# A change to a kernel

A Trainium2 kernel in raw Bass for eight cores. Each change is traced through the code before it is run; then its result is given, and at the end why.

## The inputs

From the reference program:

~~~python
D_MODEL = 1024
BATCH = 16
SEQ = 2048
DEPTH = 1
NSA_HEADS = 8
NSA_KV_HEADS = 2
NSA_GROUP = NSA_HEADS // NSA_KV_HEADS
HEAD_DIM = 64
CMP_BLOCK = 32
CMP_STRIDE = 16
CMP_HIDDEN = 256
SEL_BLOCK = 64
SEL_TOPK = 8
WINDOW = 256
WIN_QBLOCK = 128
FORCE_SCORE = 1.0e4
RET_HEADS = 4
RET_QK_DIM = 64
RET_V_DIM = 128
RET_CHUNK = 128
D_FF = 4 * D_MODEL
ROPE_THETA = 10000.0
EPS = 1e-6
NEG_INF = -1.0e30
NSA_Q_DIM = NSA_HEADS * HEAD_DIM
NSA_KV_DIM = NSA_KV_HEADS * HEAD_DIM
NSA_GATE_DIM = 3 * NSA_HEADS
RET_QK_WIDTH = RET_HEADS * RET_QK_DIM
RET_V_WIDTH = RET_HEADS * RET_V_DIM
MIX_WIDTH = NSA_Q_DIM + RET_V_WIDTH
IN_SIZES = [NSA_Q_DIM, NSA_KV_DIM, NSA_KV_DIM, NSA_KV_DIM, NSA_KV_DIM, NSA_KV_DIM, NSA_KV_DIM,
            NSA_GATE_DIM, RET_QK_WIDTH, RET_QK_WIDTH, RET_V_WIDTH, RET_V_WIDTH]
IN_WIDTH = sum(IN_SIZES)
def setup_inputs(seed: int = 0) -> dict:
    key = jax.random.key(seed)
    ks = jax.random.split(key, 16)
    nrm = lambda k, shape, s: jax.random.normal(k, shape, jnp.float32) * s
    L = DEPTH
    return {
        "x": nrm(ks[0], (BATCH, SEQ, D_MODEL), 1.0),
        "ln1_w": 1.0 + nrm(ks[1], (L, D_MODEL), 0.02),
        "w_in": nrm(ks[2], (L, D_MODEL, IN_WIDTH), D_MODEL ** -0.5),
        "q_norm_w": 1.0 + nrm(ks[3], (L, HEAD_DIM), 0.02),
        "k_norm_w": 1.0 + nrm(ks[4], (L, 3, HEAD_DIM), 0.02),
        "cmp_pe_k": nrm(ks[5], (L, CMP_BLOCK, HEAD_DIM), 0.02),
        "cmp_pe_v": nrm(ks[6], (L, CMP_BLOCK, HEAD_DIM), 0.02),
        "cmp_wk1": nrm(ks[7], (L, CMP_BLOCK * HEAD_DIM, CMP_HIDDEN), (CMP_BLOCK * HEAD_DIM) ** -0.5),
        "cmp_wk2": nrm(ks[8], (L, CMP_HIDDEN, HEAD_DIM), CMP_HIDDEN ** -0.5),
        "cmp_wv1": nrm(ks[9], (L, CMP_BLOCK * HEAD_DIM, CMP_HIDDEN), (CMP_BLOCK * HEAD_DIM) ** -0.5),
        "cmp_wv2": nrm(ks[10], (L, CMP_HIDDEN, HEAD_DIM), CMP_HIDDEN ** -0.5),
        "ret_norm_w": 1.0 + nrm(ks[11], (L, RET_HEADS, RET_V_DIM), 0.02),
        "w_out": nrm(ks[12], (L, MIX_WIDTH, D_MODEL), MIX_WIDTH ** -0.5),
        "ln2_w": 1.0 + nrm(ks[13], (L, D_MODEL), 0.02),
        "w_up": nrm(ks[14], (L, D_MODEL, D_FF), D_MODEL ** -0.5),
        "w_down": nrm(ks[15], (L, D_FF, D_MODEL), D_FF ** -0.5),
    }
~~~

## The kernel

This version passes the check below. Parts that the changes do not touch are left out, as marked.

~~~python
from contextlib import ExitStack
import numpy as np
import concourse.bass as bass
import concourse.mybir as mybir
from concourse.bass_utils import run_bass_kernel_spmd
F32 = mybir.dt.float32
BF16 = mybir.dt.bfloat16
ALU = mybir.AluOpType
AF = mybir.ActivationFunctionType
NEG = -30000.0
S = 2048
D = 1024
CH = 512
NCH_FULL = S // CH
EPS = 1e-6
def _consts():
    c = {}
    c["c_ident"] = np.eye(128, dtype=np.float32)
    R = np.zeros((64, 64), np.float32)
    for m in range(32):
        R[m, m + 32] = -1.0
        R[m + 32, m] = 1.0
    rt = np.zeros((128, 128), np.float32)
    rt[:64, :64] = R.T
    rt[64:, 64:] = R.T
    c["c_rt"] = rt
    on = np.zeros((128, 128), np.float32)
    on[:64, :64] = 1.0 / 64
    on[64:, 64:] = 1.0 / 64
    c["c_ones"] = on
    half = 32
    inv = (10000.0 ** (-np.arange(half, dtype=np.float32) / half)).astype(np.float32)
    ang = np.arange(S, dtype=np.float32)[:, None] * inv[None, :]
    cos = np.cos(ang).astype(np.float32).T
    sin = np.sin(ang).astype(np.float32).T
    c["c_cos"] = np.concatenate([cos, cos, cos, cos], 0)
    c["c_sin"] = np.concatenate([sin, sin, sin, sin], 0)
    cc = np.arange(128)[:, None]
    tt = np.arange(S)[None, :]
    c["c_cmpmask"] = np.where((16 * cc + 31 <= tt) & (cc < 127), 0.0, NEG).astype(np.float32)
    k = np.arange(128)[:, None]
    q = np.arange(128)[None, :]
    c["c_trile"] = np.where(k <= q, 0.0, NEG).astype(np.float32)
    c["c_trigt"] = np.where(k > q, 0.0, NEG).astype(np.float32)
    E = np.zeros((32, S), np.float32)
    for j in range(32):
        E[j, 64 * j:64 * j + 64] = 1.0
    c["c_E"] = E
    cs = np.arange(127) * 16
    jb = np.arange(32)
    ov = ((cs[:, None] < (jb[None, :] + 1) * 64) & (cs[:, None] + 32 > jb[None, :] * 64)).astype(np.float32)
    ovl = np.zeros((128, 33), np.float32)
    ovl[:127, :32] = ov
    ovl[:127, 32] = 1.0
    c["c_ovl"] = ovl
    t = np.arange(S)
    cur = t // 64
    forced = (jb[None, :] == 0) | (jb[None, :] == cur[:, None]) | (jb[None, :] == cur[:, None] - 1)
    valid = jb[None, :] <= cur[:, None]
    bias = np.where(forced, 1.0e4, np.where(valid, 0.0, -1.0)).astype(np.float32)
    c["c_selbias"] = np.ascontiguousarray(bias.reshape(16, 128, 32).transpose(1, 0, 2))
    H = 4
    lg = np.log(1.0 - 2.0 ** (-5.0 - np.arange(H, dtype=np.float64)))
    i = np.arange(128, dtype=np.float64)
    dm = np.zeros((128, H, 128), np.float64)
    for h in range(H):
        dm[:, h, :] = (i[None, :] >= i[:, None]) * np.exp(-lg[h] * (i[:, None] + 1.0)) / 8.0
    c["c_dmatp"] = dm.astype(np.float32)
    c["c_zeta8"] = (np.exp(lg[None, :] * (127.0 - i[:, None])) / 8.0).astype(np.float32)
    xi = np.exp(lg[:, None] * (i[None, :] + 1.0))
    xi2 = np.zeros((128, 2, 128), np.float64)
    for j in range(2):
        xi2[:64, j, :] = xi[2 * j][None, :]
        xi2[64:, j, :] = xi[2 * j + 1][None, :]
    c["c_xi"] = xi2.astype(np.float32)
    c["_gamma_c"] = [float(np.exp(lg[h] * 128.0)) for h in range(H)]
    return c
def build(NB=2, NCH=NCH_FULL, consts=None):
    nc = bass.Bass("TRN2", target_bir_lowering=False)
    gamma_c = consts["_gamma_c"]
    NT = NB * NCH
    def din(name, shape):
        return nc.dram_tensor(name, list(shape), F32, kind="ExternalInput").ap()
# ... lines 84 to 91 left out
    wv2_d = din("cmp_wv2", [256, 64])
    lnw1_d = din("ln1_t", [128, 8])
    lnw2_d = din("ln2_t", [128, 8])
    qkw_d = din("qkw_t", [128, 4])
    pek_d = din("pek_t", [128, 16])
    pev_d = din("pev_t", [128, 16])
    retw_d = din("retw", [1, 512])
    cd = {k: din(k, v.shape) for k, v in consts.items() if not k.startswith("_")}
    kept_d = nc.dram_tensor("kept", [26, 128, 4096], BF16, kind="Internal").ap()
    out_d = nc.dram_tensor("out", [NB, S, D], F32, kind="ExternalOutput").ap()
    pe, act, dve, pool, sp = nc.tensor, nc.scalar, nc.vector, nc.gpsimd, nc.sync
    with ExitStack() as es:
        def sb(name, shape, dt=F32):
            return es.enter_context(nc.sbuf_tensor("sb_" + name, list(shape), dt))[:]
        ident = sb("ident", [128, 128], BF16)
        rt = sb("rt", [128, 128], BF16)
        onesb = sb("onesb", [128, 128], BF16)
        cs = sb("cs", [128, 2, CH], F32)
        cmpmask = sb("cmpmask", [128, S], BF16)
        trile = sb("trile", [128, 128], BF16)
        trigt = sb("trigt", [128, 128], BF16)
        selbias = sb("selbias", [128, 16, 32], F32)
        dmatp = sb("dmatp", [128, 4, 128], F32)
        zeta8 = sb("zeta8", [128, 4], F32)
        xit = sb("xit", [128, 2, 128], F32)
        lnw1 = sb("lnw1", [128, 8], F32)
        lnw2 = sb("lnw2", [128, 8], F32)
        qkw = sb("qkw", [128, 4], F32)
        pek = sb("pek", [128, 16], BF16)
        pev = sb("pev", [128, 16], BF16)
        retw = sb("retw", [128, 512], F32)
        wg = sb("wg", [128, 8, 24], BF16)
        wk2 = sb("wk2", [128, 2, 64], BF16)
        wv2 = sb("wv2", [128, 2, 64], BF16)
        epsb = sb("epsb", [128, 1], F32)
        biasH = sb("biasH", [128, 4], F32)
        ksT = sb("ksT", [96, 2, S], BF16)
# ... lines 129 to 132 left out
        vcw = sb("vcw", [128, 2, 8, 34], BF16)
        kcmpT = sb("kcmpT", [96, 2, 128], BF16)
        vcmpT = sb("vcmpT", [64, 2, 128], BF16)
        vcmp_aug = sb("vcmp_aug", [128, 2, 98], BF16)
        state = sb("state", [64, 4, 128], F32)
        state_bf = sb("state_bf", [96, 4, 128], BF16)
# ... lines 139 to 141 left out
        QT = sb("QT", [96, 8, CH], BF16)
# ... lines 143 to 155 left out
        tokx = sb("tokx", [128, 2, D], BF16)
        t1y = sb("t1y", [128, 2 * CH], F32)
        t1 = [t1y[:, i * CH:(i + 1) * CH] for i in range(2)]
        ysb = [t1y[:, i * 512:(i + 1) * 512].rearrange("p (h v) -> p h v", h=4) for i in range(2)]
        t2 = [sb(f"t2_{i}", [128, CH], F32) for i in range(2)]
        PT = [sb(f"PT{i}", [128, CH], BF16) for i in range(4)]
        HT = sb("HT", [128, 2, 64], BF16)
# ... lines 163 to 167 left out
        rd = [sb(f"rd{i}", [128, 4], F32) for i in range(2)]
        rdi = [sb(f"rdi{i}", [128, 4], F32) for i in range(2)]
        ff = [sb(f"ff{i}", [128, 4], F32) for i in range(2)]
        otmp = sb("otmp", [128, 4, 64], F32)
        innb = sb("innb", [128, 4, 128], BF16)
        st6 = sb("st6", [128, 4, 6], F32)
        mv = sb("mv", [128, 4, 2], F32)
        stv = sb("stv", [128, 4], F32)
        actT = [sb(f"actT{i}", [128, 4, CH], BF16) for i in range(4)]
        relu_t = sb("relu_t", [128, CH], F32)
        WS = [sb(f"WS{i}", [128, 4096], BF16) for i in range(4)]
        bank = [es.enter_context(nc.psum_tensor(f"pb{i}", [128, 512], F32))[:] for i in range(8)]
        bankh = [b.bitcast(BF16) for b in bank]
        names = ["const_in", "const_sw", "dve_init", "ident_in", "lnw1_in", "x_in0", "x_in1", "x_in2", "x_in3", "xs_in", "x_out0", "x_out1", "x_out2", "x_out3", "cs_in",
                 "pe_ln", "pe_proj", "pe_cmp", "pe_score", "pe_pv", "pe_ret", "pe_wout", "pe_up", "pe_down",
                 "act_ln", "act_proj", "act_cmp", "act_exp", "act_mask", "act_ret", "act_mix", "act_up",
                 "dve_ln", "dve_proj", "dve_cmp", "dve_branch", "dve_topk", "dve_ret", "dve_res",
                 "ws_in0", "ws_in1", "ws_in2", "ws_in3", "kept_in0", "kept_in1", "kept_in2", "kept_in3",
                 "kept_out0", "kept_out1", "kept_out2", "kept_out3"]
        sems = {nm: es.enter_context(nc.semaphore(nm)) for nm in names}
        count = dict.fromkeys(names, 0)
        tok = {}
        def up(name, by=1):
            count[name] += by
            return sems[name], by
        def at(name):
            return sems[name], count[name]
        def ffn_keys(n):
            ups = [(n, "U", fc) for fc in range(8)]
            downs = [(n, "D", fc) for fc in range(8)]
            return ups[0:4] + downs[0:2] + ups[4:6] + downs[2:4] + ups[6:8] + downs[4:8]
        keys = []
        for n in range(NT):
            keys += [(n, k) for k in ("S0", "S4", "S1", "S2", "S3", "S5", "CK", "CV")]
            keys += ffn_keys(n - 1) if n > 0 else []
            keys += [(n, "O0"), (n, "O1")]
        keys += ffn_keys(NT - 1)
        item = {k: i for i, k in enumerate(keys)}
        place = {}
        for k in keys:
            place.setdefault(k[1:], len(place))
        fresh = [keys.index((0,) + k[1:]) == i for i, k in enumerate(keys)]
        def width(i):
            return 2048 if keys[i][1] == "S1" else 4096
        def wslot(key, pattern, **kw):
            return WS[item[key] % 4][:, 0:width(item[key])].rearrange(pattern, **kw)
        evac = [None] * 8
        BANKS = {"A": (0, 1, 2, 3), "acc": (4, 5), "down": (6, 7), "wout": (4, 5, 6, 7)}
        turn = dict.fromkeys(BANKS, 0)
        def ring(which):
            turn[which] += 1
            return BANKS[which][(turn[which] - 1) % len(BANKS[which])]
        NTASK = 11
        KEY = ["S0"] * 4 + ["S1"] + ["S2"] * 2 + ["S3"] * 4
        COL = [0, 128, 256, 384, 0, 0, 256, 0, 128, 256, 384]
        WCOL = [0] * 4 + [1, 2, 3] + [None] * 4
        def tokens(rows, odd):
            return rows.rearrange("p (b h two) -> p two h b", h=8, two=2)[:, odd]
        def rope_dst(n, i):
            t0 = (n % NCH) * CH
            if i < 4:
                return (QT[0:64, 2 * i, :], 0), (QT[0:64, 2 * i + 1, :], 64)
            if i == 4:
                return [(kcw[odd * 64:(odd + 1) * 64, g, :, 1:33], g * 64, odd) for g in range(2) for odd in range(2)]
            if i < 7:
                kt = ksT if i == 5 else kwT
                return (kt[0:64, 0, t0:t0 + CH], 0), (kt[0:64, 1, t0:t0 + CH], 64)
            r = rqxT[0:64] if i < 9 else rkT[0:64]
            j = (i - 7) % 2
            return (r[:, 2 * j, :], 0), (r[:, 2 * j + 1, :], 64)
        def attention_order(n):
            ci = n % NCH
            pieces = [("ret", n, s, p) for s in range(4) for p in range(8)][::-1]
            pend = []
            pushed = 0
            for g in range(2):
                for stage in ("c", "w", "s"):
                    kts = {"c": [0], "w": list(range(max(0, 4 * ci - 2), 4 * ci + 4)),
                           "s": list(range(4 * ci + 4))}[stage]
                    for r in range(4):
                        for kt in kts:
                            yield (stage + "_score", n, g, r, kt)
                            pend.append((stage, g, r, kt, kt == kts[0], kt == kts[-1]))
                            pushed += 1
                            final = stage == "s" and r == 3 and kt == kts[-1]
                            flush = final or (stage != "s" and r == 3 and kt == kts[-1])
                            while len(pend) > (0 if flush else 2):
                                stg, g_, r_, kt_, first, last = pend.pop(0)
                                yield (stg + "_pv", n, g_, r_, kt_, first, last)
                                if last:
                                    yield ("branch", n, g_, r_, stg)
                                    if pieces:
                                        yield pieces.pop()
                            if pushed % 3 == 0 and pieces:
                                yield pieces.pop()
                    if stage == "c":
                        yield ("topk", n, g)
                    if stage == "w":
                        yield ("maskT", n, g)
            while pieces:
                yield pieces.pop()
        def dense_order(n):
            at_chain = {}
            if n + 1 < NT:
                for t in range(4):
                    at_chain[6 + 12 * t] = [("ln", n + 1, "x", t)] + ([("xs", n + 1, t + 1)] if t < 3 else [])
                    at_chain[16 + 12 * t] = [("T", n + 1, "x", t)]
            chain = 0
            for p in range(4):
                for fc in {0: (0, 1, 2, 3), 1: (4, 5), 2: (6, 7), 3: ()}[p]:
                    for fs in range(4):
                        if n > 0:
                            yield ("up", n - 1, fc, fs), 2
                        for st in at_chain.get(chain, []):
                            yield st, 1
# ... lines 283 to 285 left out
                for t in range(4):
                    for nh in range(2):
# ... lines 288 to 291 left out
                        chain += 1
                    if n > 0 and p == 3:
                        yield ("store", n - 1, t), 0
                if n > 0:
                    yield ("wfree", (n - 1, "D", 2 * p)), 0
                    yield ("wfree", (n - 1, "D", 2 * p + 1)), 0
        def weight(st, ci):
            if st[0] in ("c_score", "s_score"):
                return 4.5 - (max(0, st[4] - 4 * ci) if st[0] == "s_score" else 0)
            if st[0] == "w_score":
                dg = st[4] - 4 * ci
                return min(3, dg + 2) - max(0, dg) + 1.5
            return {"ret": 2, "topk": 8, "maskT": 6}.get(st[0], 0)
# ... lines 305 to 311 left out
            def run(least):
                nonlocal done_d, at_
                while at_ < len(dense) and least > 0:
                    yield dense[at_][0]
                    done_d += dense[at_][1]
                    least -= dense[at_][1] == 2
                    at_ += 1
# ... lines 319 to 390 left out
        def pe_program():
            for st in order():
                kind = st[0]
                if kind == "init":
                    pe.wait_ge(*tok["ident"])
                    pe.wait_ge(*tok["init"])
                elif kind == "consts":
                    pe.wait_ge(*tok["const", 0])
                    pe.wait_ge(*tok["const", 1])
                elif kind == "T":
                    _, n, what, t = st
                    rows = tokx[:, t % 2, :] if what == "x" else tokb[:, t, :]
                    b = ring("wout" if what == "h" else "A")
                    if what == "m":
                        pe.wait_ge(*tok["branches", n])
                        pe.wait_ge(*tok["ret_out", n, t])
                    else:
# ... lines 408 to 440 left out
                elif kind == "rope_norm":
                    _, n, j = st
                    if 0 <= j < NTASK and WCOL[j] is not None:
# ... lines 444 to 446 left out
                        pe.matmul(bank[b], onesb, sqb[j % 2], start=True, stop=True,
                                  skip_group_check=True).then_inc(*up("pe_proj"))
                        tok["ms", n, j] = b, at("pe_proj")
                elif kind == "rope":
                    _, n, i = st
                    if 0 <= i < NTASK:
# ... lines 453 to 455 left out
                        pe.matmul(bank[b], rt, qnb[i % 3], start=True, stop=True,
                                  skip_group_check=True).then_inc(*up("pe_proj"))
                        tok["rot", n, i] = b, at("pe_proj")
                elif kind == "kvg":
# ... lines 460 to 496 left out
                elif kind == "bias":
# ... lines 498 to 500 left out
                    b = ring("A")
                    pe.wait_ge(*tok["w", key])
                    pe.wait_ge(*evac[b])
                    for mh in range(2):
# ... lines 505 to 510 left out
                elif kind == "cmp1":
# ... lines 512 to 514 left out
                    w1 = wslot(key, "p (i m) -> p i m", i=16)
                    pe.wait_ge(*tok["w", key])
                    pe.wait_ge(*tok["vc_rows" if kv else "kc_rows", n])
                    for mh in range(2):
# ... lines 519 to 525 left out
                        tok["hid", n, kv, mh] = b, at("pe_cmp")
                    tok["wlast", key] = at("pe_cmp")
                elif kind == "cmp2":
                    _, n, kv = st
                    w2 = wv2 if kv else wk2
                    pe.wait_ge(*tok["hidT", n, kv])
                    for g in range(2):
                        b = ring("A")
                        pe.wait_ge(*evac[b])
                        for mh in range(2):
                            mm = pe.matmul(bank[b][0:64, 0:32], w2[:, mh, :], HT[:, mh, g * 32:(g + 1) * 32],
                                           start=mh == 0, stop=mh == 1, skip_group_check=True)
                        mm.then_inc(*up("pe_cmp"))
                        tok["kvcmp", n, kv, g] = b, at("pe_cmp")
                elif kind == "cmp3":
                    _, n = st
                    for g in range(2):
                        b = ring("A")
                        pe.wait_ge(*tok["vcmpT", n, g])
                        pe.wait_ge(*evac[b])
                        pe.transpose(bankh[b][:, 0:64], vcmpT[:, g, :], ident[0:64, 0:64]).then_inc(*up("pe_cmp"))
                        tok["vcmp", n, g] = b, at("pe_cmp")
                elif kind in ("c_score", "w_score", "s_score"):
                    _, n, g, r, kt = st
                    ci = n % NCH
                    t0 = ci * CH
                    hq = g * 4 + r
                    b = ring("A")
                    if kind == "c_score":
                        if r == 0:
                            pe.wait_ge(*tok["kcmp", n, g])
                            pe.wait_ge(*tok["roped", n, 6])
                        pe.wait_ge(*evac[b])
                        pe.matmul(bank[b], kcmpT[:, g, :], QT[:, hq, :], start=True, stop=False,
                                  skip_group_check=True)
                        mm = pe.matmul(bank[b], ident, cmpmask[:, t0:t0 + CH], start=False, stop=True,
                                       skip_group_check=True)
                        lo, hi = 0, 512
                    elif kind == "w_score":
                        dg = kt - 4 * ci
                        qa, qb = max(0, dg), min(3, dg + 2)
                        lo, hi = qa * 128, (qb + 1) * 128
                        pe.wait_ge(*evac[b])
                        mm = pe.matmul(bank[b][:, lo:hi], kwT[:, g, kt * 128:(kt + 1) * 128], QT[:, hq, lo:hi],
                                       start=True, stop=False, skip_group_check=True)
                        if qa == dg:
                            mm = pe.matmul(bank[b][:, qa * 128:(qa + 1) * 128], ident, trile, start=False,
                                           stop=qb != dg + 2, skip_group_check=True)
                        if qb == dg + 2:
                            mm = pe.matmul(bank[b][:, qb * 128:(qb + 1) * 128], ident, trigt, start=False, stop=True,
                                           skip_group_check=True)
                    else:
                        dg = kt - 4 * ci
                        if kt == 0:
                            pe.wait_ge(*tok["maskrows", n, g, r])
                        lo, hi = max(0, dg) * 128, 512
                        pe.wait_ge(*evac[b])
                        mm = pe.matmul(bank[b][:, lo:hi], ksT[:, g, kt * 128:(kt + 1) * 128], QT[:, hq, lo:hi],
                                       start=True, stop=dg < 0, skip_group_check=True)
                        if dg >= 0:
                            mm = pe.matmul(bank[b][:, dg * 128:(dg + 1) * 128], ident, trile, start=False, stop=True,
                                           skip_group_check=True)
                    mm.then_inc(*up("pe_score"))
                    tok["score", st[1:], kind[0]] = b, lo, hi, at("pe_score")
                elif kind in ("c_pv", "w_pv", "s_pv"):
# ... lines 591 to 598 left out
                    v = {"c_pv": vcmp_aug[:, g, 0:97], "w_pv": vw_aug[:, kt, g, 0:65], "s_pv": vs_aug[:, kt, g, 0:65]}
                    pe.wait_ge(*tok["exp", (n, g, r, kt), kind[0]])
                    if kind == "c_pv" and r == 0:
                        pe.wait_ge(*tok["vcmp_aug", n, g])
                    if first:
                        pe.wait_ge(*evac[b])
# ... lines 605 to 716 left out
        def act_program():
            slots = 0
            for st in order():
                kind = st[0]
                if kind == "init":
                    act.wait_ge(*tok["init"])
                elif kind == "consts":
                    act.wait_ge(*tok["const", 0])
                    act.wait_ge(*tok["const", 1])
                elif kind == "ln":
                    _, n, what, t = st
# ... lines 728 to 761 left out
                elif kind == "vc":
                    _, n = st
                    act.wait_ge(*tok["vc", n])
                    act.wait_ge(*tok["tail", n])
                    for g in range(2):
                        for odd in range(2):
# ... lines 768 to 830 left out
                elif kind == "maskT":
# ... lines 832 to 834 left out
                    for r in range(4):
                        act.activation(QT[64:96, g * 4 + r, :], bankh[b][64:96, 0:512], AF.Copy).then_inc(*up("act_mask"))
                        evac[b] = tok["maskrows", n, g, r] = at("act_mask")
                elif kind == "ret":
# ... lines 839 to 856 left out
                elif kind == "up":
# ... lines 858 to 862 left out
                    evac[b] = at("act_up")
                    act.wait_ge(*at("act_up"))
                    if fs == 0 and ("actT_read", fc % 4) in tok:
                        act.wait_ge(*tok["actT_read", fc % 4])
                    act.activation(actT[fc % 4][:, fs, :], relu_t, AF.Square).then_inc(*up("act_up"))
                    tok["actT", n, fc] = at("act_up")
                yield
        def dve_program():
            chains = 0
            for st in order():
                kind = st[0]
                if kind == "load":
                    dve.memset(epsb, EPS)
                    dve.memset(vs_aug, 1.0)
                    dve.memset(vw_aug, 1.0)
                    dve.memset(vcmp_aug, 1.0)
                    dve.memset(kcmpT, 0.0)
                    dve.memset(kwT[64:96], 0.0)
                    dve.memset(QT[64:96], 0.0)
                    dve.memset(rqxT[64:96], 0.0)
                    dve.memset(rkT[64:96], 0.0)
                    dve.memset(vcmpT, 0.0)
                    dve.memset(mneg, 0.0)
                    dve.memset(ss, 0.0).then_inc(*up("dve_init"))
                    tok["init"] = at("dve_init")
                    evac[:] = [tok["init"]] * 8
                elif kind == "init":
                    dve.wait_ge(*tok["init"])
                    dve.wait_ge(*tok["lnw1"])
                elif kind == "consts":
                    dve.wait_ge(*tok["const", 0])
                    dve.wait_ge(*tok["const", 1])
                elif kind == "tail":
                    _, n = st
                    if n % NCH == 0:
                        dve.memset(state, 0.0)
                        dve.memset(state_bf, 0.0)
                        dve.memset(kcw, 0.0)
                        dve.memset(vcw, 0.0).then_inc(*up("dve_proj"))
                        tok["state_bf", n, 0] = at("dve_proj")
                    else:
                        dve.wait_ge(*tok["vc_rows", n - 1])
                        for w in (kcw, vcw):
                            c = dve.tensor_copy(w[:, :, :, 0:1], w[:, :, :, 32:33])
                        c.then_inc(*up("dve_proj"))
                    tok["tail", n] = at("dve_proj")
                elif kind == "ln":
                    _, n, what, t = st
                    col = 8 * n + (4 if what == "h" else 0) + t
                    src = xs if what == "x" and n > 0 else xh[:, t, :]
                    dve.wait_ge(*tok["rs1", n, what, t])
                    dve.tensor_scalar(tokx[:, t % 2, :] if what == "x" else tokb[:, t, :], src, rstd[:, col:col + 1], None, ALU.mult).then_inc(*up("dve_ln"))
                    tok["rows", n, what, t] = at("dve_ln")
                elif kind == "T" and st[2] != "m":
                    _, n, what, t = st
                    lnw, dst = (lnw1, T8[0]) if what == "x" else (lnw2, T8[1])
                    b, ready = tok["T", n, what, t]
                    dve.wait_ge(*ready)
                    dve.tensor_tensor(dst[:, :, t * 128:(t + 1) * 128], bankh[b].rearrange("p (j q) -> p j q", j=8),
                                      lnw.unsqueeze(2).broadcast_to([128, 8, 128]), ALU.mult).then_inc(*up("dve_ln"))
                    evac[b] = tok["feat", n, what, t] = at("dve_ln")
                elif kind == "rope_norm":
                    _, n, j = st
                    if 0 <= j < NTASK and WCOL[j] is not None:
                        b, _ready = tok["proj", n, j]
                        dve.wait_ge(*tok["rs", n, j])
# ... lines 929 to 984 left out
                elif kind == "cmp3":
                    _, n = st
                    for g in range(2):
                        b, ready = tok["vcmp", n, g]
                        dve.wait_ge(*ready)
                        dve.tensor_copy(vcmp_aug[:, g, 0:64], bankh[b][:, 0:64]).then_inc(*up("dve_cmp"))
                        evac[b] = tok["vcmp_aug", n, g] = at("dve_cmp")
                elif kind == "branch":
# ... lines 993 to 1003 left out
                    dve.wait_ge(*tok["pv", n, g, r])
                    dve.tensor_scalar(rd[x], o3[:, :, e - 1], 1e-30, None, ALU.max).then_inc(*up("dve_branch"))
                    dve.wait_ge(*at("dve_branch"))
                    dve.reciprocal(rdi[x], rd[x]).then_inc(*up("dve_branch"))
# ... lines 1008 to 1011 left out
                    if stage == "c":
                        dve.tensor_tensor(dst, o3[:, :, 0:64], scale, ALU.mult).then_inc(*up("dve_branch"))
                        dve.tensor_tensor(sctmp, o3[:, :, 64:96], rdi[x].unsqueeze(2).broadcast_to([128, 4, 32]),
                                          ALU.mult).then_inc(*up("dve_branch"))
# ... lines 1016 to 1019 left out
                    else:
# ... lines 1021 to 1023 left out
                        out_ = tokb[:, :, hq * 64:(hq + 1) * 64] if stage == "s" else dst
                        dve.tensor_tensor(out_, dst, otmp, ALU.add).then_inc(*up("dve_branch"))
                    tok["branches", n] = at("dve_branch")
                elif kind == "topk":
                    _, n, g = st
                    dve.wait_ge(*tok["branches", n])
                    for qs in range(4):
                        a = dve.max(m8[:, qs, :], score[:, qs, :])
                    a.then_inc(*up("dve_topk"))
                    dve.wait_ge(*at("dve_topk"))
                    dve.tensor_scalar(thr, m8[:, :, 7], -0.5, None, ALU.max).then_inc(*up("dve_topk"))
                    dve.wait_ge(*at("dve_topk"))
                    dve.tensor_tensor(sctmp, score, thr.unsqueeze(2).broadcast_to([128, 4, 32]),
                                      ALU.is_ge).then_inc(*up("dve_topk"))
                    dve.wait_ge(*at("dve_topk"))
                    dve.tensor_scalar(mneg[:, :, 64:96], sctmp, -NEG, NEG, ALU.mult, ALU.add).then_inc(*up("dve_topk"))
                    tok["mneg", n, g] = at("dve_topk")
                elif kind == "ret":
# ... lines 1042 to 1091 left out
                elif kind == "wout":
                    _, n, t = st
                    dve.wait_ge(*tok["x", n, t])
                    for nh in range(2):
                        b, ready = tok["wout", n, t, nh]
                        dst = xh[:, t, nh * 512:(nh + 1) * 512]
                        dve.wait_ge(*ready)
                        dve.tensor_tensor(dst, dst, bank[b], ALU.add).then_inc(*up("dve_res"))
                        evac[b] = tok["res", n, t] = tok["added", t, nh] = at("dve_res")
                elif kind == "down":
# ... lines 1102 to 1105 left out
                    dve.wait_ge(*tok["added", t, nh])
                    dve.tensor_tensor(dst, dst, bank[b], ALU.add).then_inc(*up("dve_res"))
                    evac[b] = tok["added", t, nh] = tok["done", n, t] = at("dve_res")
                yield
        def cols(w, a, b):
            return w[:, a:b].rearrange("(kc p) n -> p kc n", p=128)
        def pool_program():
            def load(i):
                key = keys[i]
                slot = WS[i % 4]
                name = f"ws_in{i % 4}"
                kind = key[1] if isinstance(key, tuple) else key[:2]
                w8 = slot.rearrange("p (kc n) -> p kc n", kc=8)
                if kind == "S1":
                    pool.dma_start(wslot(key, "p (kc n) -> p kc n", kc=8), cols(w_in_d, 512, 768)).then_inc(*up(name, 16))
                elif kind in ("S0", "S2", "S3", "S4", "S5"):
                    c0 = {"S0": 0, "S2": 768, "S3": 1304, "S4": 1816, "S5": 2328}[kind]
                    pool.dma_start(w8, cols(w_in_d, c0, c0 + 512)).then_inc(*up(name, 16))
                elif kind in ("CK", "CV"):
                    wd = wk1_d if kind == "CK" else wv1_d
                    pool.dma_start(slot.rearrange("p (i m) -> p i m", i=16),
                                   wd.rearrange("(i p) m -> p i m", p=128)).then_inc(*up(name, 16))
                elif kind in ("O0", "O1"):
                    c0 = 512 * int(kind[1])
                    pool.dma_start(w8, cols(w_out_d, c0, c0 + 512)).then_inc(*up(name, 16))
                elif kind == "U":
                    c0 = key[2] * 512
                    pool.dma_start(w8, cols(w_up_d, c0, c0 + 512)).then_inc(*up(name, 16))
                else:
                    c0 = key[2] * 512
                    pool.dma_start(slot.rearrange("p (fs n) -> p fs n", fs=4),
                                   w_down_d[c0:c0 + 512, :].rearrange("(fs p) n -> p fs n", p=128)
                                   ).then_inc(*up(name, 16))
                tok["w", key] = at(name)
            def keep(i):
                pool.wait_ge(*tok["w", keys[i]])
                pool.dma_start(kept_d[place[keys[i][1:]], :, 0:width(i)],
                             WS[i % 4][:, 0:width(i)]).then_inc(*up(f"kept_out{i % 4}", 16))
                tok["kept", i] = at(f"kept_out{i % 4}")
            for st in order():
                kind = st[0]
                if kind == "load":
                    pool.dma_start(ident, cd["c_ident"]).then_inc(*up("ident_in", 16))
                    tok["ident"] = at("ident_in")
                    load(0)
                    for dst, key in ((rt, "c_rt"), (onesb, "c_ones"), (cmpmask, "c_cmpmask"),
                                     (trile, "c_trile"), (trigt, "c_trigt")):
                        pool.dma_start(dst, cd[key]).then_inc(*up("const_sw", 16))
                    pool.wait_ge(*tok["init"])
                    for g in range(2):
                        pool.dma_start(ksT[64:96, g, :], cd["c_E"]).then_inc(*up("const_sw", 16))
                        pool.dma_start(vcmp_aug[:, g, 64:97], cd["c_ovl"]).then_inc(*up("const_sw", 16))
                    pool.dma_start(pek, pek_d).then_inc(*up("const_sw", 16))
                    pool.dma_start(pev, pev_d).then_inc(*up("const_sw", 16))
                    pool.dma_start(wg, cols(w_in_d, 1280, 1304)).then_inc(*up("const_sw", 16))
                    pool.dma_start(wk2, wk2_d.rearrange("(mh p) d -> p mh d", p=128)).then_inc(*up("const_sw", 16))
                    pool.dma_start(wv2, wv2_d.rearrange("(mh p) d -> p mh d", p=128)).then_inc(*up("const_sw", 16))
                    tok["const", 0] = at("const_sw")
                    for i in range(1, 4):
                        load(i)
                elif kind == "consts":
                    for i in range(2):
                        keep(i)
                elif kind == "wfree":
                    i = item[st[1]] + 2
                    if i < len(keys) and fresh[i]:
                        keep(i)
                    i += 2
                    if i < len(keys) and fresh[i]:
                        pool.wait_ge(*tok["wlast", st[1]])
                        if fresh[i - 4]:
                            pool.wait_ge(*tok["kept", i - 4])
                        load(i)
                yield
        def sp_program():
            def xload(n, t):
                r0 = (n % NCH) * CH + t * 128
                sp.dma_start(xh[:, t, :], x_d[n // NCH, r0:r0 + 128, :]).then_inc(*up(f"x_in{t}", 16))
                tok["x", n, t] = at(f"x_in{t}")
            def cosload(n):
                t0 = (n % NCH) * CH
                sp.dma_start(cs[:, 0, :], cd["c_cos"][:, t0:t0 + CH]).then_inc(*up("cs_in", 16))
                sp.dma_start(cs[:, 1, :], cd["c_sin"][:, t0:t0 + CH]).then_inc(*up("cs_in", 16))
                tok["cs", n] = at("cs_in")
            for st in order():
                kind = st[0]
                if kind == "load":
# ... lines 1193 to 1197 left out
                    for dst, src in ((selbias, cd["c_selbias"]),
                                     (dmatp, cd["c_dmatp"]), (zeta8, cd["c_zeta8"]), (xit, cd["c_xi"]),
                                     (lnw2, lnw2_d), (qkw, qkw_d),
                                     (retw, retw_d.broadcast_to([128, 512]))):
                        sp.dma_start(dst, src).then_inc(*up("const_in", 16))
                    tok["const", 1] = at("const_in")
                elif kind == "cosload":
# ... lines 1205 to 1208 left out
                elif kind == "xs":
# ... lines 1210 to 1213 left out
                    elif n > 1:
                        sp.wait_ge(*tok["rows", n - 1, "x", 3])
                    sp.dma_start(xs, x_d[n // NCH, r0:r0 + 128, :]).then_inc(*up("xs_in", 16))
                    tok["xs", n, t] = at("xs_in")
                elif kind == "wfree":
# ... lines 1219 to 1227 left out
                elif kind == "store":
                    _, n, t = st
                    r0 = (n % NCH) * CH + t * 128
                    sp.wait_ge(*tok["done", n, t])
                    sp.dma_start(out_d[n // NCH, r0:r0 + 128, :], xh[:, t, :]).then_inc(*up(f"x_out{t}", 16))
                    tok["stored", n, t] = at(f"x_out{t}")
                    if n + 1 < NT:
# ... lines 1235 to 1242 left out
        for _ in order():
# ... lines 1244 to 1246 left out
_CONSTS = None
def _host_inputs(inputs, NB, cores):
    global _CONSTS
    if _CONSTS is None:
        _CONSTS = _consts()
# ... lines 1252 to 1273 left out
    for ci in range(cores):
# ... lines 1275 to 1278 left out
def kernel(**inputs):
    global _CONSTS
    if _CONSTS is None:
        _CONSTS = _consts()
    n = 8
    NB = 2
    nc = build(NB=NB, NCH=NCH_FULL, consts=_CONSTS)
    maps = _host_inputs(inputs, NB, n)
    res = run_bass_kernel_spmd(nc, maps, core_ids=list(range(n)))
    out = np.concatenate([r["out"] for r in res.results], axis=0)
    return out.astype(np.float32)
~~~

## The check

Each version is built for the chip and then run in the instruction-level simulator with its race detector on. The run must end, and the outputs must be finite and agree with the reference within bounds. A version can fail by a data race, a semaphore race, a deadlock, NaN or inf, wrong values, a read of memory that it has not written, or a refusal by the build. The simulator fills memory that was never written with NaN and refuses most reads of bytes that still belong to an earlier tile.

## Change 1, to the kernel above

~~~diff
--- before.py
+++ after.py
@@ -35,9 +35,10 @@
     sin = np.sin(ang).astype(np.float32).T
     c["c_cos"] = np.concatenate([cos, cos, cos, cos], 0)
     c["c_sin"] = np.concatenate([sin, sin, sin, sin], 0)
-    cc = np.arange(128)[:, None]
-    tt = np.arange(S)[None, :]
-    c["c_cmpmask"] = np.where((16 * cc + 31 <= tt) & (cc < 127), 0.0, NEG).astype(np.float32)
+    j = np.arange(32)
+    c["c_step"] = ((np.arange(CH)[None, :] + 1) // 16 == j[:, None]).astype(np.float32)
+    hidden = np.arange(128)[None, None, :] > 32 * np.arange(NCH_FULL)[None, :, None] + j[:, None, None] - 2
+    c["c_later"] = np.where(hidden, NEG, 0.0).astype(np.float32)
     k = np.arange(128)[:, None]
     q = np.arange(128)[None, :]
     c["c_trile"] = np.where(k <= q, 0.0, NEG).astype(np.float32)
@@ -52,7 +53,8 @@
     ovl = np.zeros((128, 33), np.float32)
     ovl[:127, :32] = ov
     ovl[:127, 32] = 1.0
-    c["c_ovl"] = ovl
+    there = np.arange(128)[:, None] <= 32 * np.arange(NCH_FULL)[None, :] + 30
+    c["c_ovl"] = np.where(there[:, :, None], ovl[:, None, :], 0.0).astype(np.float32)
     t = np.arange(S)
     cur = t // 64
     forced = (jb[None, :] == 0) | (jb[None, :] == cur[:, None]) | (jb[None, :] == cur[:, None] - 1)
@@ -107,7 +109,9 @@
         rt = sb("rt", [128, 128], BF16)
         onesb = sb("onesb", [128, 128], BF16)
         cs = sb("cs", [128, 2, CH], F32)
-        cmpmask = sb("cmpmask", [128, S], BF16)
+        step = sb("step", [96, CH], BF16)
+        later = sb("later", [96, NCH_FULL, 128], BF16)
+        ovl = sb("ovl", [128, NCH_FULL, 33], BF16)
         trile = sb("trile", [128, 128], BF16)
         trigt = sb("trigt", [128, 128], BF16)
         selbias = sb("selbias", [128, 16, 32], F32)
@@ -183,7 +187,7 @@
                  "act_ln", "act_proj", "act_cmp", "act_exp", "act_mask", "act_ret", "act_mix", "act_up",
                  "dve_ln", "dve_proj", "dve_cmp", "dve_branch", "dve_topk", "dve_ret", "dve_res",
                  "ws_in0", "ws_in1", "ws_in2", "ws_in3", "kept_in0", "kept_in1", "kept_in2", "kept_in3",
-                 "kept_out0", "kept_out1", "kept_out2", "kept_out3"]
+                 "kept_out0", "kept_out1", "kept_out2", "kept_out3", "pool_rows"]
         sems = {nm: es.enter_context(nc.semaphore(nm)) for nm in names}
         count = dict.fromkeys(names, 0)
         tok = {}
@@ -249,19 +253,18 @@
                             yield (stage + "_score", n, g, r, kt)
                             pend.append((stage, g, r, kt, kt == kts[0], kt == kts[-1]))
                             pushed += 1
-                            final = stage == "s" and r == 3 and kt == kts[-1]
-                            flush = final or (stage != "s" and r == 3 and kt == kts[-1])
-                            while len(pend) > (0 if flush else 2):
+                            final = stage == "s" and g == 1 and r == 3 and kt == kts[-1]
+                            while len(pend) > (0 if final else 2):
                                 stg, g_, r_, kt_, first, last = pend.pop(0)
                                 yield (stg + "_pv", n, g_, r_, kt_, first, last)
                                 if last:
                                     yield ("branch", n, g_, r_, stg)
+                                    if stg == "c" and r_ == 3:
+                                        yield ("topk", n, g_)
                                     if pieces:
                                         yield pieces.pop()
                             if pushed % 3 == 0 and pieces:
                                 yield pieces.pop()
-                    if stage == "c":
-                        yield ("topk", n, g)
                     if stage == "w":
                         yield ("maskT", n, g)
             while pieces:
@@ -554,11 +557,10 @@
                     if kind == "c_score":
                         if r == 0:
                             pe.wait_ge(*tok["kcmp", n, g])
+                            pe.wait_ge(*tok["cmp_rows", n])
                             pe.wait_ge(*tok["roped", n, 6])
                         pe.wait_ge(*evac[b])
-                        pe.matmul(bank[b], kcmpT[:, g, :], QT[:, hq, :], start=True, stop=False,
-                                  skip_group_check=True)
-                        mm = pe.matmul(bank[b], ident, cmpmask[:, t0:t0 + CH], start=False, stop=True,
+                        mm = pe.matmul(bank[b], kcmpT[:, g, :], QT[:, hq, :], start=True, stop=True,
                                        skip_group_check=True)
                         lo, hi = 0, 512
                     elif kind == "w_score":
@@ -878,7 +880,6 @@
                     dve.memset(vcmp_aug, 1.0)
                     dve.memset(kcmpT, 0.0)
                     dve.memset(kwT[64:96], 0.0)
-                    dve.memset(QT[64:96], 0.0)
                     dve.memset(rqxT[64:96], 0.0)
                     dve.memset(rkT[64:96], 0.0)
                     dve.memset(vcmpT, 0.0)
@@ -897,6 +898,8 @@
                     if n % NCH == 0:
                         dve.memset(state, 0.0)
                         dve.memset(state_bf, 0.0)
+                        dve.memset(kcmpT[0:64], 0.0)
+                        dve.memset(vcmpT, 0.0)
                         dve.memset(kcw, 0.0)
                         dve.memset(vcw, 0.0).then_inc(*up("dve_proj"))
                         tok["state_bf", n, 0] = at("dve_proj")
@@ -1148,13 +1151,11 @@
                     pool.dma_start(ident, cd["c_ident"]).then_inc(*up("ident_in", 16))
                     tok["ident"] = at("ident_in")
                     load(0)
-                    for dst, key in ((rt, "c_rt"), (onesb, "c_ones"), (cmpmask, "c_cmpmask"),
+                    for dst, key in ((rt, "c_rt"), (onesb, "c_ones"), (step[64:96], "c_step"), (later[64:96], "c_later"), (ovl, "c_ovl"),
                                      (trile, "c_trile"), (trigt, "c_trigt")):
                         pool.dma_start(dst, cd[key]).then_inc(*up("const_sw", 16))
-                    pool.wait_ge(*tok["init"])
                     for g in range(2):
                         pool.dma_start(ksT[64:96, g, :], cd["c_E"]).then_inc(*up("const_sw", 16))
-                        pool.dma_start(vcmp_aug[:, g, 64:97], cd["c_ovl"]).then_inc(*up("const_sw", 16))
                     pool.dma_start(pek, pek_d).then_inc(*up("const_sw", 16))
                     pool.dma_start(pev, pev_d).then_inc(*up("const_sw", 16))
                     pool.dma_start(wg, cols(w_in_d, 1280, 1304)).then_inc(*up("const_sw", 16))
@@ -1164,8 +1165,26 @@
                     for i in range(1, 4):
                         load(i)
                 elif kind == "consts":
-                    for i in range(2):
-                        keep(i)
+                    pool.wait_ge(*tok["const", 0])
+                    pool.wait_ge(*tok["init"])
+                elif kind == "tail":
+                    _, n = st
+                    ci = n % NCH
+                    if n > 0:
+                        pool.wait_ge(*tok["branches", n - 1])
+                    for g in range(2):
+                        a = pool.tensor_copy(vcmp_aug[:, g, 64:97], ovl[:, ci, :])
+                    a.then_inc(*up("pool_rows"))
+                    pool.wait_ge(*at("pool_rows"))
+                    for g in range(2):
+                        pool.tensor_copy(kcmpT[64:96, g, :], later[64:96, ci, :])
+                    for hq in range(8):
+                        a = pool.tensor_copy(QT[64:96, hq, :], step[64:96])
+                    a.then_inc(*up("pool_rows"))
+                    tok["cmp_rows", n] = at("pool_rows")
+                    if n == 0:
+                        for i in range(2):
+                            keep(i)
                 elif kind == "wfree":
                     i = item[st[1]] + 2
                     if i < len(keys) and fresh[i]:
~~~

### Trace

1. Hunks in diff order:
   - `_consts`: `c_cmpmask` goes. `c_step` (32,512) and `c_later` (32,4,128) come. `c_ovl` becomes (128,4,33).
   - SBUF: `cmpmask` is replaced by `step`, `later` and `ovl`.
   - Semaphore `pool_rows` is added.
   - `attention_order`: the pending list is flushed only at the very end, and `topk` follows the branch of stage c with r 3.
   - PE `c_score`: one matmul instead of two, plus a wait on `cmp_rows`.
   - DVE: the start-up memset of `QT[64:96]` goes. `tail` clears `kcmpT[0:64]` and `vcmpT` at a batch start.
   - Pool: new constant loads, a moved wait on `init`, copies at `tail`, and `keep(0)` and `keep(1)` moved there.

2. Is the mask arithmetic equal to the old one? The old condition 16c+31 <= 512ci+t gives c <= 32ci + (t+1)//16 - 2. Row j of `step` is one where (t+1)//16 == j, and `c_later` hides c > 32ci + j - 2. For t=0, j=0 and every c is hidden. For t=31, j=2 and c=0 is visible at ci=0. For t=300, j=18 and c <= 32ci+16 is visible. All three agree. The product is NEG times one, added once in the same PSUM sum as before.

3. For t=511, (t+1)//16 = 32, and no row has that number. Does that query see blocks that it must not see? Its limit is c <= 32ci+30, which is exactly `there`. Columns 64:97 of `vcmp_aug`, the denominator included, are therefore zero for later c. Columns 0:64 come from `vcmpT`, and later blocks are zero there if nothing has written them in this batch. The key column is likewise zero, so the score is 0, exp gives 1, and 1 times 0 adds nothing. This needs clean columns in the second batch.

4. Clean columns: at n=4, `n % NCH == 0`, and DVE runs `memset(kcmpT[0:64], 0.0)` and `memset(vcmpT, 0.0)`. At n=0 the start-up memsets do the same. Column 127 is zero in both tensors if only 127 blocks are stored; the line that stores a block is left out. The 33-slot window (one tail slot and 32 new) yields blocks up to 32ci+30, which matches `there`.

5. Can the n=4 memsets overtake readers from n=3? On DVE they follow the final branch of n=3, which waits `tok["pv", ...]`. The Trainium skill's TensorE page states that matmuls complete in program order, so all `c_score` reads and the transposes of `vcmpT` have ended. New writers come behind the `tail` token, which the last memset increments after those two on the same FIFO engine. The ACT side prints `act.wait_ge(*tok["tail", n])` in `vc`.

6. Trace of the new order at ci=0, g=0. Four c scores are pushed, and after them the pvs of r=0 and r=1 are out with two pending. The first w score pops c r=2. The second pops c r=3, whose branch is followed by `topk`. Sixteen w scores exist, so `topk` precedes `maskT`. `maskT` comes after the last w score, with two w pvs pending. The two last s pvs of g=0 pop during the c stage of g=1. At g=1 r=3 of stage s, `final` empties the list, so no pv is lost. The order is FIFO, so an accumulation group still ends with its branch before the next one starts.

7. Does `mneg` survive until PE has read it? `topk` for g=1 waits for a branch whose pv is later on PE than `maskT` for g=0. `score` and `sctmp` stay on DVE, with `topk` right behind its own branch and before the c branch of the next g. PT has four buffers, and at most three scores are pending, as before within a stage. The wait for `branches` reads the count set by that branch. That closes the reorder as far as printed. Ring A usage by the left-out `ret` code cannot be followed, but a piece is still popped at least at every third push until the list is empty.

8. `QT[64:96]` now has three uses: step rows in stage c, any finite rows against zero `kwT` rows in stage w, and mask rows in stage s. Does ACT overwrite rows that a w score still reads? ACT's mask copy takes the output of PE transposes queued after all w scores of that g; its wait is in left-out lines 832 to 834. Completion in order covers those scores. Heads 4 to 7 keep their step rows until the mask of g=1.

9. The first reader after the dropped memset is `c_score` with r=0. It waits `cmp_rows`, and this wait comes before every w or s score of the tile. Rows 64:96 for all eight heads are written by the loop `for hq in range(8)`. No uninitialised read follows.

10. Pool's rewrite for n waits `branches` of n-1. The last branch follows the last pv, which follows every score and every `maskrows` wait, so ACT's writes and PE's reads of `QT`, `kcmpT` and `vcmp_aug` are behind it. This assumes that `tail` n stands after attention n-1 in `order`, which is left out; `dense_order` as printed does not yield `tail`. DVE's copy into columns 0:64 touches other bytes than Pool's columns 64:97.

11. Does one increment cover several Pool copies? The Trainium skill's GPSIMD page says that each core takes its share of instructions in turn and that an instruction completes when all eight cores are done. The two 128-partition copies end with an increment and a wait. The next ten all lie on partitions 64 to 95, cores 4 and 5, and the last increments. `pool_rows` grows by 2 per tail, and PE waits for the even value. No copy reads another's output, and all operands are SBUF, which Pool may access.

12. Sources: `step[64:96]`, `later[64:96]` and `ovl` are loaded by Pool DMAs on `const_sw`. Pool waits for the full `tok["const", 0]` at `consts`, then for `init`, which covers the start-up memsets of `vcmp_aug` and `kcmpT`. The removed earlier wait had guarded the `c_ovl` DMA, now gone. `ksT[64:96]` has no start-up memset, and neither do the other DMA targets behind it. The f32 to bf16 casts are issued by Pool, as required. Space: 4096 bytes go and 1024+1024+264 come per partition.

13. `keep(0)` and `keep(1)` now run at `tail` 0. `wfree` of S0 reads `tok["kept", 0]`, so `tail` 0 must precede it in `order`; that line is left out. `tail` must precede the task 4 write of `kcw`, but its place against `wfree` of S0 is unseen. The Pool waits name tokens created earlier in the shared order, so they form no cycle.

14. Weighing: no fault was found. The riskiest new access is Pool's rewrite of `QT[64:96]` and `kcmpT[64:96]`, closed by `pool.wait_ge(*tok["branches", n - 1])` on one side and `pe.wait_ge(*tok["cmp_rows", n])` on the other. The missing row for t=511 is closed by `there` and the batch memsets. What remains is the unseen place of `tail` in `order`. The forecast is a pass.

Verdict before the run: it passes the check (chance of passing: 86 in 100).

### Result

The version passed the check.

## Why change 1 passed

A near version failed with a data race:

~~~text
RaceCondition: Serialization hazard (Pool instruction with Q7 core 4 reading SBUF partitions 64-79 then Pool instruction with Q7 core 0 reading SBUF partitions 64-79): the earlier instruction is Pool instruction #24 and engine Pool is only synchronized with Pool instructions through #4 when the current instruction issues; two Q7 cores both reading, or both writing, the same 16 SBUF partitions at the same time can corrupt data and hang the Pool engine (seen on trn2 hardware). Make the Pool engine wait for the earlier instruction's completion before it issues the current one.
Earlier instruction:
[cut]
~~~

From that version to this one:

~~~diff
--- before.py
+++ after.py
@@ -1174,5 +1174,8 @@
                         pool.wait_ge(*tok["branches", n - 1])
                     for g in range(2):
-                        pool.tensor_copy(vcmp_aug[:, g, 64:97], ovl[:, ci, :])
+                        a = pool.tensor_copy(vcmp_aug[:, g, 64:97], ovl[:, ci, :])
+                    a.then_inc(*up("pool_rows"))
+                    pool.wait_ge(*at("pool_rows"))
+                    for g in range(2):
                         pool.tensor_copy(kcmpT[64:96, g, :], later[64:96, ci, :])
                     for hq in range(8):
~~~

The rule comes from the message: two Q7 cores must not both read, or both write, the same 16 SBUF partitions at once, whatever the bytes. A Pool compute instruction counts its cores from the operand's start partition. `pool.tensor_copy(vcmp_aug[:, g, 64:97], ovl[:, ci, :])` starts at 0, so core 4 handles partitions 64-79. `pool.tensor_copy(kcmpT[64:96, g, :], later[64:96, ci, :])` and the `QT[64:96, hq, :]` copies start at 64, so core 0 handles 64-79 and core 1 handles 80-95. Issue order on Pool does not hold core 0 back until core 4 is done.

In this version `a.then_inc(*up("pool_rows"))` and `pool.wait_ge(*at("pool_rows"))` stand between the two groups. The near version lacked both, and its message reports core 4 and then core 0 reading partitions 64-79. Among the Pool copies only the `ovl` ones start at partition 0, so the earlier instruction is one of them; the later one is one of the ten that start at 64, likely the first `later` copy, since the message names only #24.

Going the other way, from the ten copies to the next tile's `ovl` copies, `pool.wait_ge(*tok["branches", n - 1])` orders them through PE's wait on `cmp_rows`. Inside each group the core map is the same, so a core meets only its own earlier work.

The trace in hindsight. The forecast was right. The decisive matter is in step 11, which noted that the two 128-partition copies "end with an increment and a wait" but did not see what that wait prevents. Its words "cores 4 and 5" are false: operands that start at partition 64 use cores 0 and 1, while core 4 reaches 64-79 only in the copies that start at 0. So the step's remark that no copy reads another's output missed the real hazard, shared partitions. Step 2's "For t=0, j=0 and every c is hidden" is false as written: it holds only at ci=0, and at ci=1 the limit c <= 32ci - 2 leaves c=0 to 30 visible, in the old mask and the new alike, so the step's conclusion stands. Steps 4, 5, 7, 8, 10 and 13 rested partly on left-out lines; the pass settles for the simulator that `tail` stands where `kept`, `branches` and `cmp_rows` need it. Nothing was run on a chip.

To carry over. When a change puts Pool compute instructions with different start partitions next to each other, map each one's Q7 cores from its operand's start and require a completion wait wherever two cores would read, or write, the same 16 partitions, even if the bytes differ.
